# A change to a kernel

A Trainium2 kernel in raw Bass. Each change is traced through the code before it is run; then its result is given, and at the end why.

## The inputs

From the reference program:

~~~python
D_MODEL = 1024
BATCH = 1
SEQ = 512
DEPTH = 4
CHUNK = 64
N_MIXERS = 3
CONV_A_WIDTH = 31
CONV_C_WIDTH = 3
SGU_BLOCK = 128
SGU_HEADS = 8
SGU_WIDTH = 2 * D_MODEL
SGU_GROUP = SGU_WIDTH // SGU_HEADS
D_FF = -(-8 * D_MODEL // (3 * 256)) * 256
D_PLE = 256
ALPHA = (2 * DEPTH) ** 0.25
BETA = (8 * DEPTH) ** -0.25
LN_EPS = 1e-5
N_A = (DEPTH + 2) // 3
N_B = (DEPTH + 1) // 3
N_C = DEPTH // 3
kernel_name = "interleaved_conv_sgu_shortconv_deepnorm_trunk"
_drawn_inputs = setup_inputs
def setup_inputs(seed: int = 0) -> dict:
    key = jax.random.key(seed)
    ks = jax.random.split(key, 32)
    f32 = jnp.float32
    def nrm(k, shape, scale):
        return jax.random.normal(k, shape, f32) * scale
    D, E = D_MODEL, SGU_WIDTH
    return {
        "x": nrm(ks[0], (BATCH, SEQ, D), 1.0),
        "p": nrm(ks[1], (DEPTH, BATCH, SEQ, D_PLE), 1.0),
        "a_w_pw1": nrm(ks[2], (N_A, D, 2 * D), D ** -0.5),
        "a_b_pw1": nrm(ks[3], (N_A, 2 * D), 0.02),
        "a_w_dw": nrm(ks[4], (N_A, CONV_A_WIDTH, D), CONV_A_WIDTH ** -0.5),
        "a_b_dw": nrm(ks[5], (N_A, D), 0.02),
        "a_ln_g": 1.0 + nrm(ks[6], (N_A, D), 0.02),
        "a_ln_b": nrm(ks[7], (N_A, D), 0.02),
        "a_w_pw2": nrm(ks[8], (N_A, D, D), BETA * D ** -0.5),
        "b_w_in": nrm(ks[9], (N_B, D, 2 * E), D ** -0.5),
        "b_b_in": nrm(ks[10], (N_B, 2 * E), 0.02),
        "b_ln_g": 1.0 + nrm(ks[11], (N_B, E), 0.02),
        "b_ln_b": nrm(ks[12], (N_B, E), 0.02),
        "b_w_s": nrm(ks[13], (N_B, SGU_HEADS, SGU_BLOCK, SGU_BLOCK), SGU_BLOCK ** -0.5),
        "b_b_s": 1.0 + nrm(ks[14], (N_B, SGU_HEADS, SGU_BLOCK), 0.02),
        "b_w_out": nrm(ks[15], (N_B, E, D), BETA * E ** -0.5),
        "c_w_in": nrm(ks[16], (N_C, D, 3 * D), D ** -0.5),
        "c_w_conv": nrm(ks[17], (N_C, CONV_C_WIDTH, D), CONV_C_WIDTH ** -0.5),
        "c_w_out": nrm(ks[18], (N_C, D, D), BETA * D ** -0.5),
        "ln1_g": 1.0 + nrm(ks[19], (DEPTH, D), 0.02),
        "ln1_b": nrm(ks[20], (DEPTH, D), 0.02),
        "ln2_g": 1.0 + nrm(ks[21], (DEPTH, D), 0.02),
        "ln2_b": nrm(ks[22], (DEPTH, D), 0.02),
        "ffn_w_gate": nrm(ks[23], (DEPTH, D, D_FF), D ** -0.5),
        "ffn_w_up": nrm(ks[24], (DEPTH, D, D_FF), D ** -0.5),
        "ffn_w_down": nrm(ks[25], (DEPTH, D_FF, D), BETA * D_FF ** -0.5),
        "ple_w_gate": nrm(ks[26], (DEPTH, D, D), D ** -0.5),
        "ple_w_proj": nrm(ks[27], (DEPTH, D_PLE, D), D_PLE ** -0.5),
        "ple_norm_g": 1.0 + nrm(ks[28], (DEPTH, D), 0.02),
    }
def setup_inputs(seed=0):
    import zlib
    import numpy as np
    out = dict(_drawn_inputs(seed))
    spreads = {}
    factors = {'a_b_pw1': 8.0,
     'a_b_dw': 8.0,
     'a_ln_g': 54.896,
     'a_ln_b': 55.532,
     'b_b_in': 8.0,
     'b_ln_g': 64.0,
     'b_ln_b': 64.0,
     'b_b_s': 64.0,
     'ple_norm_g': 3.228,
     'ln1_g': 3.374,
     'ln1_b': 3.429,
     'ln2_g': 3.327,
     'ln2_b': 3.459}
    for name, (base, spread) in spreads.items():
        noise = np.random.default_rng([zlib.crc32(name.encode()), seed]).standard_normal(out[name].shape)
        drawn = base * np.exp(spread * noise) if base else spread * noise
        out[name] = __import__('jax').numpy.asarray(drawn.astype(out[name].dtype))
    for name, factor in factors.items():
        out[name] = (out[name] * factor).astype(out[name].dtype)
    return out
~~~

## The kernel

This version passes the check below. Parts that the changes do not touch are left out, as marked.

~~~python
from contextlib import ExitStack
import concourse.bass as bass
from concourse import mybir
ALU = mybir.AluOpType
ACT = mybir.ActivationFunctionType
F32 = mybir.dt.float32
F32R = mybir.dt.float32r
P = 128
BANK = 512
D_MODEL = 1024
SEQ = 512
DEPTH = 4
CHUNK = 64
X_PIECES = ((0, 1), (1, 1), (2, 2), (4, 2), (6, 2))
TAPS_A = 31
# ... lines 16 to 22 left out
K_SHARED = 6
SHARED = 2
PHASED = ((4, 0), (5, 0), (3, K_SHARED), (6, 0))
TILE_ROWS = P // 2
# ... lines 27 to 34 left out
DT = D_MODEL // P
FT = D_FF // P
# ... lines 37 to 39 left out
UK = 2
RING = 6
TILES = 4
LEAD = 4
HALF = SEQ // 2
SKEW = 4
AHEAD = RING - SKEW
PLAIN = 2
PAIRS = D_FF // P - 2 * PLAIN
# ... lines 49 to 54 stand in the diff
        self.tail_g, self.whole = g, None
    def used(self, ku):
        return self.mark + ku + 1 if ku < self.units - 1 else self.end()
    def tile(self, j):
        return self.mark + self.units - 1 + j + 1
    def end(self):
        return self.mark + self.units - 1 + TILES
class Stage:
    def __init__(self, kind, layer, k_tiles):
        self.kind, self.layer, self.k_tiles = kind, layer, k_tiles
        self.groups = []
        self.src0 = self.gate0 = self.prod0 = self.norm = self.apply = self.out0 = None
def plan():
    stages, freed = [], {}
    at = {"unit": 0, "g": 0, "mark": 0, "x": DT, "gate": 0, "prod": 0, "halves": 0, "apply": 0, "whole": 0, "pair": 0}
    def stage(kind, layer, k_tiles, n_groups, source=DT, skip=None, first=0):
# ... lines 71 to 75 left out
        for i in range(first, first + n_groups):
            at["g"] += i == skip
            grp = Group(s, i, at["g"], at["unit"], PAIR_UNITS if kind == "ffn_pairs" else k_tiles // UK, at["mark"])
# ... lines 79 to 112 left out
    def write(s, tiles=DT):
        s.out0 = at["x"]
        at["x"] += tiles
    for layer in range(DEPTH):
# ... lines 117 to 124 left out
        elif layer % 3 == 1:
            table_g = at["g"]
            freed[table_g] = ("rowsum_saved", 1)
            at["g"] += 1
            stage("sgu_v", layer, DT, 4).table_g = table_g
# ... lines 130 to 132 left out
            for q, g in enumerate(s.mix_g):
# ... lines 134 to 159 left out
def trunk(nc, ins, out):
    stages, totals, freed = plan()
    by_kind = {}
    for s in stages:
        by_kind[s.kind, s.layer] = s
    ctx = ExitStack()
    with ctx:
        base = [nc.sbuf_base]
        def sb(name, words, dt=F32):
            at = -(-base[0] // 32) * 32
            base[0] = at + 4 * words
# ... lines 171 to 180 stand in the diff
        sb("a_end", TILE_ROWS)
        a_f32 = also("a_f32", 2 * DT * SEQ, F32, a_at)
        a_blocks = also("a_blocks", 2 * DT * SEQ + TILE_ROWS, F32R, a_at)
        h_hi, h_at = sb("h_hi", FT * SEQ, F32R)
        h_lo, _ = sb("h_lo", FT * SEQ, F32R)
        h_f32 = also("h_f32", 2 * FT * SEQ, F32, h_at)
        tmp, tmp_at = sb("tmp", 6 * SEQ)
        sums_lo = also("sums_lo", 2 * SEQ, F32R, tmp_at + 4 * 4 * SEQ)
        mean, mean_at = sb("mean", SEQ)
        var, _ = sb("var", SEQ)
        mean_var = also("mean_var", 2 * SEQ, F32R, mean_at)
        pair_sums = also("pair_sums", 2 * SEQ, F32, mean_at)
        rstd, rstd_at = sb("rstd", SEQ)
# ... lines 194 to 208 stand in the diff
            return tiles(t, m, n, width).rearrange("p (n s) -> p n s", n=n)
        def many(ap, n):
            return ap.rearrange("p (o w) -> p o w", o=1).broadcast_to([P, n, ap.shape[1]])
        def bank(g, j, n=1):
            b = (g % 2) * TILES + j
            return psum[:, b * BANK:(b + n) * BANK]
        def banks3(g, j, n):
            return bank(g, j, n).rearrange("p (n s) -> p n s", n=n)
        def hcol(ap, h):
            return ap[:, h * HALF:(h + 1) * HALF]
# ... lines 219 to 226 left out
        def half_bank(s, h, i):
            if s.kind == "conv_in":
                return bank(s.taps_g + 1, 2 + i)
            return bank(s.groups[-1].tail_g + 1, 2 * h + i)
# ... lines 231 to 246 left out
        HL = FT
# ... lines 248 to 251 left out
        PROJ, PROJ_SQ = DT, 0
        V_BIAS, ROW_SUM, B_S, W_T, W_S = HL + 10, HL + 14, HL + 16, HL + 18, HL + 20
        def u_tile(f):
            return (8 + f, h_hi, 8 + f) if f < FT - 8 else (HL + 8 + f - (FT - 8), h_lo, 8 + f - (FT - 8))
        p_raw = tile3(a_f32, 2, 2).rearrange("p n s -> p (n s)")
        pt_hi, pt_lo = tiles(a_hi, 4, 2), tiles(a_hi, 6, 2)
        x_in = a_f32[:, 0:TT * D_MODEL]
        v = a_f32[:, 0:TT * SGU_WIDTH].rearrange("p (t e) -> p t e", t=TT)
# ... lines 260 to 265 left out
        SPLIT_TILES = [m for m, _ in PHASED] + [DT - 1]
# ... lines 267 to 281 left out
        SHARED_AT = (TAPS_A + 1) * TILE_ROWS
# ... lines 283 to 322 left out
        def pair_slots(u):
# ... lines 324 to 327 left out
            slots = [(first + WORK * (n % WORK - 1) + i) % RING for i in range(WORK)]
            return hi_u[slots[0]][:, 0:3 * HALF], hi_u[slots[1]], hi_u[slots[2]], hi_f32[slots[2]]
# ... lines 330 to 344 left out
        def out_sb(m0, n):
            half, c = m0 // TILES, m0 % TILES * P
            return tile3(a_f32, TT * half, TT)[:, :, c:c + n * P]
# ... lines 348 to 365 left out
        def work_freed(u):
# ... lines 367 to 369 left out
            return pe_done, used[s.groups[0].unit - (RING - WORK + 1, 1)[n - 1]]
        def hi_freed(u):
            for s in stages:
                if s.kind == "ffn_pairs" and 0 <= u - s.groups[-1].unit - PAIR_UNITS < RING:
# ... lines 374 to 376 left out
        def slot_freed(u):
            return pe_done, used[u - RING]
        def sem(name):
            return ctx.enter_context(nc.semaphore(name))
        raw_landed = [sem(f"raw_landed{r}") for r in range(RING)]
# ... lines 382 to 419 left out
        half_stats = sem("half_stats")
# ... lines 421 to 488 left out
            def add(self, ins_):
                ins_.then_inc(self.s, 1)
                self.n += 1
# ... lines 492 to 518 left out
        def _(sp):
            def load(u, parts):
                if u >= RING:
                    sp.wait_ge(*slot_freed(u))
                dst = raw_u[u % RING].rearrange("p (a n) -> p a n", a=UK)
                for to, view in parts:
                    sp.dma_start(dst[to], view).then_inc(raw_landed[u % RING], 16)
            def parts_of(s, grp, k0):
                rows, whole = slice(k0, k0 + UK), slice(None)
                if s.kind == "ffn_in":
                    both = [ins[name][s.layer].rearrange("(a p) n -> p a n", p=P) for name in ("ffn_w_gate", "ffn_w_up")]
                    return [((whole, whole, slice(256 * i, 256 * (i + 1))),
                             view[:, rows, 256 * grp.index:256 * (grp.index + 1)]) for i, view in enumerate(both)]
                view, columns = w_src(s)
                starts = [c + step * grp.index for c, step in columns]
                if len(starts) == 2:
                    return [((whole, whole, slice(256 * i, 256 * (i + 1))), view[:, rows, c:c + 256])
                            for i, c in enumerate(starts)]
                return [((whole, i), view[:, k0 + i, starts[0]:starts[0] + BANK]) for i in range(UK)]
            def load_pair(s, grp, ku):
                u, f = grp.unit + ku, SPLIT_AT + grp.index
                sp.wait_ge(*slot_freed(u))
                dst = raw_u[u % RING].rearrange("p (i k n) -> p i k n", i=2, k=TILES)
                for i, name in enumerate(("ffn_w_gate", "ffn_w_up")):
                    view = ins[name][s.layer].rearrange("(k e p) n -> p e k n", e=PAIR_UNITS, p=P)
                    sp.dma_start(dst[:, i], view[:, ku, :, f * P:(f + 1) * P])\
                      .then_inc(raw_landed[u % RING], 16)
# ... lines 546 to 573 left out
            for s in stages:
                for grp in s.groups:
                    for ku in range(grp.units):
# ... lines 577 to 594 left out
                        load(u, parts_of(s, grp, ku * UK))
                        if grp.unit + ku == RING - 1:
# ... lines 597 to 605 left out
            for part, (m0, n) in enumerate(OUT_PARTS):
# ... lines 607 to 611 left out
        def _(pool):
            pool.memset(ident[:, :], 0.0).then_inc(const_ready, 1)
            pool.memset(ones[:, :], 1.0 / D_MODEL).then_inc(const_ready, 1)
# ... lines 615 to 625 left out
        def _(pe):
            pe.wait_ge(const_ready, 3)
            def turn_x(m):
                pe.wait_ge(x_landed[next(c for c, (m0, n) in enumerate(X_PIECES) if m0 <= m < m0 + n)], 16)
                if m >= TILES:
                    pe.wait_ge(xf_ready, m - TILES + 1)
                for t in range(TT):
                    last = pe.transpose(bank(1, m % TILES)[:, t * P:(t + 1) * P],
                                        x_in[:, t * D_MODEL + m * P:t * D_MODEL + (m + 1) * P], ident[:, :])
                last.then_inc(x_t_done, 1)
            def turn_rows():
                pe.wait_ge(row_landed, 16 * N_ROW_DMAS)
                pe.wait_ge(xf_ready, DT)
                for r in range(ROW_TILES):
                    k = min(P, N_ROWS - r * P)
                    pe.transpose(psum[:, TILES * BANK + r * P:TILES * BANK + r * P + k],
# ... lines 642 to 649 left out
            def operands(slot, a, j, hi, lo, by_token):
                if by_token:
                    return (*(x[:, j * P:(j + 1) * P] for x in (hi, lo)),
                            *(x[slot][:, a * BANK:(a + 1) * BANK] for x in (hi_u, lo_u)))
                return (*(x[slot][:, a * BANK + j * P:a * BANK + (j + 1) * P] for x in (hi_u, lo_u)), hi, lo)
            def unit_by_k(s, grp, ku, waits, last=None, between=None):
                slot, by_token = (grp.unit + ku) % RING, s.kind == "sgu_v"
                first = grp.unit == 0
                for a in range(UK):
                    if first and ku == 0:
                        pe.wait_ge((first_lo, lo_ready)[a], 1)
                    if first and a == 1:
                        turn_x((ku + 1) * UK)
                        turn_x((ku + 1) * UK + 1)
                    k = ku * UK + a
# ... lines 665 to 678 left out
                    for j in range(TILES):
# ... lines 680 to 682 left out
                        done = pe.matmul(bank(grp.g, j), st_hi, mv_hi, start=False, stop=(ku == last and a == UK - 1),
# ... lines 684 to 687 left out
            def unit_by_tile(s, grp, ku, waits):
                slot, by_token = (grp.unit + ku) % RING, s.kind == "sgu_v"
                if grp.unit == 0:
                    turn_rows()
                if waits:
                    pe.wait_ge(x_ready, s.src0 + (ku + 1) * UK)
                for j in range(TILES):
                    for a in range(UK):
                        k = ku * UK + a
# ... lines 697 to 699 left out
                        done = pe.matmul(bank(grp.g, j), st_hi, mv_hi, start=False, stop=(a == UK - 1), skip_group_check=by_tiles(grp))
                    done.then_inc(pe_done, 1)
            def source(s, k):
# ... lines 703 to 707 left out
                if s.kind == "mixer_out" and s.layer % 3 == 1:
                    _, t, m = u_tile(k)
                    return uf_hi(k), tiles(t, m)
                if s.kind == "ple_proj":
                    return tiles(pt_hi, k), tiles(pt_lo, k)
                return tiles(a_hi, k), tiles(a_lo, k)
            def centre(s):
                pe.wait_ge(ysum_ready, s.layer // 3 + 1)
# ... lines 716 to 725 stand in the diff
                for w, x in ((0, 1), (1, 0), (0, 0)):
                    for r in range(2):
                        moving = conv_split(n, x)[r * TILE_ROWS:(r + 1) * TILE_ROWS, at:at + HALF]
                        last = pe.matmul(phase_bank(s, n, r)[:, 0:HALF], block_pair(n, e, w, r), moving,
                                         start=(e == PHASED[n][1] and (w, x) == (0, 1)),
                                         stop=(e == TAPS_A and (w, x) == (0, 0)))
                return last
# ... lines 733 to 737 left out
            def conv_taps(s):
# ... lines 739 to 741 left out
                for n, (m, k0) in enumerate(PHASED):
# ... lines 743 to 751 left out
                    for e in range(k0, TAPS_A + 1):
# ... lines 753 to 755 left out
                        last = phase_tap(s, n, e)
# ... lines 757 to 759 left out
                    last.then_inc(taps_done, 1)
                pe.wait_ge(conv_lo_ready, len(SPLIT_TILES) * (c + 1))
                pe.wait_ge(phase_out, len(PHASED) * c + len(PHASED) - 1)
                for h in range(2):
                    o = hcol(taps_bank(s, h), h)
                    for part, (k0, k1) in enumerate(LAST_PARTS):
                        if h == 0:
                            pe.wait_ge(diag_ready, n_diags * c + n_diag + part + 1)
                        for k in range(k0, k1):
                            last = last_tap(k, o, h)
                            if h == 1 and k == TAPS_LAST:
                                conv_stats(s, 0)
                    last.then_inc(taps_done, 1)
            def centre_half(s, h):
# ... lines 774 to 776 left out
                pe.matmul(hcol(centre_bank(s, h), 0), ones_r[:, :], hcol(ysum, h),
                          start=True, stop=True).then_inc(y_centred, 1)
            def stats_half(s, h):
                sum_z, sum_sq = hcol(half_bank(s, h, 0), 0), hcol(half_bank(s, h, 1), 0)
                if h == 0:
                    if s.groups[-1].whole is not None:
                        pe.wait_ge(z_whole, 2 * s.groups[-1].whole + 2)
                    pe.wait_ge(half_sums, 3 * s.norm + 1)
# ... lines 785 to 801 stand in the diff
                o = hcol(bank(grp.g, j), h) if by_tiles(grp) else hcol(bank(grp.tail_g, 2 * h + j // 2), j % 2)
                return pe.matmul(o, w, hcol(mv, h), start=start, stop=stop, skip_group_check=True)
            def starts(grp, k, j, h):
                first = k == (UK * (grp.units - SKEW) if grp.whole is not None else 0)
                return first and (h == 0 if by_tiles(grp) else j % 2 == 0)
            def half_by_k(s, grp, ku, h, normed=None, between=None):
                slot = (grp.unit + ku) % RING
                for a in range(UK):
                    k = ku * UK + a
# ... lines 811 to 813 left out
                    for j in range(TILES):
                        half_term(grp, slot, a, j, h, lo_u, hi, start=starts(grp, k, j, h))
                        half_term(grp, slot, a, j, h, hi_u, hi)
                    if normed is not None:
                        pe.wait_ge(half_lo, TILES * (2 * normed.apply + h) + k // 2 + 1)
                    for j in range(TILES):
                        done = half_term(grp, slot, a, j, h, hi_u, lo)
# ... lines 821 to 823 left out
            def half_by_tile(s, grp, ku, h, signal, normed=None):
                slot = (grp.unit + ku) % RING
                if normed is not None:
                    pe.wait_ge(half_hi, DT * (2 * normed.apply + h) + (ku + 1) * UK)
                    pe.wait_ge(half_lo, TILES * (2 * normed.apply + h) + ku + 1)
                for j in range(TILES):
                    for a in range(UK):
                        hi, lo = source(s, ku * UK + a)
                        half_term(grp, slot, a, j, h, lo_u, hi)
                        half_term(grp, slot, a, j, h, hi_u, lo)
                        done = half_term(grp, slot, a, j, h, hi_u, hi, stop=(a == UK - 1))
                    done.then_inc(signal, 1)
            def last_group(s, grp):
                whole = grp.units - SKEW
                for ku in range(whole):
                    pe.wait_ge(*lo_of_unit(grp.unit + ku))
                    unit_by_k(s, grp, ku, False, last=whole - 1)
# ... lines 841 to 890 left out
            def turn_out(part):
# ... lines 892 to 895 left out
                for m in range(m0, m0 + n):
                    g, c = out_bank(m)
                    pe.wait_ge(upd_ready, DT * (DEPTH - 1) + m + 1)
                    for t in range(TT):
                        last = pe.transpose(bank(g, t)[:, c * P:(c + 1) * P],
                                            xf[:, m * SEQ + t * P:m * SEQ + (t + 1) * P], ident[:, :])
                last.then_inc(out_t_done, 1)
# ... lines 903 to 925 left out
            def pair(s, grp):
# ... lines 927 to 929 left out
                for ku in range(PAIR_UNITS):
# ... lines 931 to 933 left out
                    x_hi, s_hi, s_lo, _ = pair_slots(u)
                    x_lo = lo_u[u % RING][:, HALF:4 * HALF]
                    own = lambda i: (piece(x_hi, i), piece(x_lo, i))
                    added = lambda i: (piece(s_hi, i), piece(s_lo, i))
                    for at, w, y in ((0, own(1), (0, 0)), (2, own(2), (1, 0)), (3, added(2), 2), (5, added(0), 0),
                                     (6, added(1), 1), (1, added(3), (1, 1)), (4, own(0), 3)):
                        o = piece(bank(grp.g, 0, TILES), at)
                        for a in range(UK):
# ... lines 942 to 945 left out
                            else:
                                y_hi, y_lo = (hcol(tiles(x, TILES * y[0] + k), y[1]) for x in (a_hi, a_lo))
# ... lines 948 to 950 left out
                            done = pe.matmul(o, w_hi_k, y_hi, start=False, stop=(ku == PAIR_UNITS - 1 and a == UK - 1),
# ... lines 952 to 954 left out
            def embed(s):
# ... lines 956 to 958 left out
                for k in range(2):
                    o = bank(s.groups[0].g + 1, k)
                    for t in range(TT):
                        last = pe.transpose(o[:, t * P:(t + 1) * P],
                                            p_raw[:, t * D_PLE + k * P:t * D_PLE + (k + 1) * P], ident[:, :])
                    last.then_inc(pt_done, 1)
            def turn_mix(s):
                take_half(s.table_g)
                pe.wait_ge(sgu_landed, 48)
                for h in range(SGU_HEADS):
                    last = pe.transpose(bank(s.table_g, 0, 2)[:, h * P:(h + 1) * P],
                                        tiles(h_f32, W_S, 2)[:, h * P:(h + 1) * P], ident[:, :])
                last.then_inc(ws_t_done, 1)
# ... lines 972 to 978 stand in the diff
                take_half(g)
                pe.wait_ge(v_ready, TT)
                for f in range(TILES * q, TILES * (q + 1)):
                    head = f * P // (SGU_WIDTH // SGU_HEADS)
                    for t in range(TT):
                        last = pe.matmul(bank(g, f % TILES)[:, t * P:(t + 1) * P], v[:, t, f * P:(f + 1) * P],
                                         tiles(h_f32, W_T, 2)[:, head * P:(head + 1) * P], start=True, stop=True)
                    last.then_inc(mix_done, 1)
# ... lines 987 to 1034 left out
        def _(act):
            own = Steps(act, act_step)
            def load_first(a, landed):
                view, columns = w_src(stages[0])
                dst = raw_u[0].rearrange("p (a n) -> p a n", a=UK)
                for i, (c, _) in enumerate(columns):
# ... lines 1041 to 1044 left out
            def split(u):
                act.wait_ge(raw_landed[u % RING], 32 * (u // RING + 1))
                if hi_freed(u):
                    act.wait_ge(*hi_freed(u))
                act.copy(hi_u[u % RING], raw_u[u % RING]).then_inc(hi_ready, 1)
            split_end = [0]
            def pair_hi(u):
                x_hi, s_hi, _, sums = pair_slots(u)
                act.wait_ge(raw_landed[u % RING], 32 * (u // RING + 1))
                if pair_unit(u)[1]:
                    act.wait_ge(*work_freed(u))
                act.copy(x_hi, raw_u[u % RING][:, HALF:4 * HALF]).then_inc(pair_x_hi, 1)
# ... lines 1057 to 1063 left out
            act.copy(ones_r[:, :], ones[:, :]).then_inc(prm_ready, 1)
            act.wait_ge(first_landed, 32)
            act.copy(hi_u[0][:, 0:BANK], raw_u[0][:, 0:BANK]).then_inc(first_hi, 1)
            for m in range(DT):
                if m == 1:
                    act.wait_ge(raw_landed[0], 32)
                    act.copy(hi_u[0][:, BANK:2 * BANK], raw_u[0][:, BANK:2 * BANK]).then_inc(hi_ready, 1)
                    split_end[0] = 1
                if m and m % UK == 0:
                    split_to(m // UK + 1)
                act.wait_ge(xf_ready, m + 1)
                act.copy(tiles(h_hi, m), tiles(xf, m)).then_inc(x_hi_ready, 1)
            split_to(RING)
            act.wait_ge(prm_t_done, ROW_TILES)
            act.copy(prm[:, 0:N_ROWS], psum[:, TILES * BANK:TILES * BANK + N_ROWS]).then_inc(prm_ready, 1)
# ... lines 1079 to 1088 stand in the diff
                c, (m, k0) = s.layer // 3, PHASED[n]
                act.activation(tap_block(n, k, 0), rep, ACT.Copy, scale=col("a_w_dw", c * TAPS_A + k, m))
                ins_ = act.activation(tap_block(n, k, 1), rep, ACT.Copy, scale=taps_lo[:, k * DT + m:k * DT + m + 1])
                if k + 1 in (phase_part(n), TAPS_A):
                    ins_.then_inc(diag_ready, 1)
            def split_with_diags(s, u):
                split_to(u + 1)
# ... lines 1096 to 1141 left out
            def conv_last_square(s, h):
# ... lines 1143 to 1145 left out
                act.activation(hcol(tiles(tmp, 3), h), hcol(tiles(h_f32, CONV_Y + DT - 1), h), ACT.Square).then_inc(sq_ready, 1)
# ... lines 1147 to 1149 left out
            def half_centre(s, h):
                act.wait_ge(y_centred, 2 * s.norm + h + 1)
                act.activation(hcol(mean, h), hcol(centre_bank(s, h), 0), ACT.Copy, scale=2.0)\
# ... lines 1153 to 1162 left out
            def half_moments(s, h):
                at = hcol(half_bank(s, h, 0), h if s.kind == "conv_in" else 0)
                act.wait_ge(half_stats, 2 * (2 * s.apply + h) + 1)
                act.activation(hcol(var, h), at, ACT.Square).then_inc(half_mean, 1)
                act.copy(hcol(mean, h), at).then_inc(half_mean, 1)
            def half_root(s, h):
                act.wait_ge(half_var, 2 * s.apply + h + 1)
                act.activation(hcol(var, h), hcol(var, h), ACT.Sqrt).then_inc(half_std, 1)
            def half_affine_pair(s, h, q):
# ... lines 1172 to 1174 left out
                func = ACT.Silu if conv else ACT.Identity
                act.wait_ge(half_norm, TILES * e + q + 1)
                for m in (2 * q, 2 * q + 1):
                    t, i = normed_tile(s, m)
                    act.activation(hcol(tiles(a_hi, m), h), hcol(tiles(t, i), h), func,
                                   bias=col(name + "_b", vec, m), scale=col(name + "_g", vec, m))\
                        .then_inc(half_hi, 1)
                for m in (2 * q, 2 * q + 1):
                    t, i = normed_tile(s, m)
                    act.wait_ge(half_hi, DT * e + m + 1)
                    act.activation(hcol(tiles(t, i), h), hcol(tiles(t, i), h), func,
# ... lines 1186 to 1224 left out
            def plain_gate(s, grp):
                act.wait_ge(pe_done, grp.tile(1))
                if grp.index == 0:
                    act.activation(by_halves(tmp, 2 * (grp.g % 2)), pair_banks(grp.g, 0), ACT.Silu).then_inc(gate_ready, 1)
                else:
                    act.activation(tiles(tmp, 2 * (grp.g % 2), 2), bank(grp.g, 0, 2), ACT.Silu).then_inc(gate_ready, 1)
# ... lines 1231 to 1238 left out
            def pairs_gate(s, p):
                act.wait_ge(pair_out, PAIRS * s.layer + p + 1)
                gate = tiles(pair_work(p), 1)
                act.activation(gate, gate, ACT.Silu, scale=-1.0).then_inc(pair_gate, 1)
# ... lines 1243 to 1272 left out
            def epilogue(s, grp):
                g = grp.g
                if s.kind == "conv_in":
# ... lines 1276 to 1282 left out
                    if grp.index == 3:
                        act.wait_ge(pe_done, s.groups[-1].end())
                        for t in (h_hi, h_lo):
                            for z in range(2):
                                no_block(t, z * (TAPS_A + 1) * TILE_ROWS)
                            last = no_block(t, SHARED_AT + (TAPS_A - K_SHARED + 1) * TILE_ROWS)
                        last.then_inc(no_blocks, 1)
# ... lines 1290 to 1331 left out
                if s.kind == "sgu_v":
                    act.wait_ge(vsum_ready, grp.index + 1)
                    vq = v[:, :, grp.index * BANK:(grp.index + 1) * BANK]
                    act.activation(vq, vq, ACT.Gelu_apprx_tanh).then_inc(gelu_v, 1)
                    if grp.index == 3:
                        act.wait_ge(vvar_ready, 1)
                        act.activation(small[:, 104:108], small[:, 104:108], ACT.Sqrt).then_inc(vstd_ready, 1)
# ... lines 1339 to 1356 left out
            def proj_squares(s, i):
                act.wait_ge(proj_freed, 2 * s.layer + i + 1)
                act.activation(tiles(a_f32, PROJ_SQ + TILES * i, 4), tiles(a_f32, PROJ + TILES * i, 4), ACT.Square)\
                    .then_inc(proj_sq, 1)
            def mixer_out(s):
                first, last = s.groups
                if s.layer % 3 == 0:
                    split_to(last.unit + AHEAD)
# ... lines 1365 to 1369 left out
                    split_to(last.unit + last.units + AHEAD)
# ... lines 1371 to 1373 left out
                for h in range(2):
                    half_centre(s, h)
                    if last.units == SKEW:
                        split_more()
                    half_first_squares(s, h)
                split_to(last.unit + last.units + AHEAD)
# ... lines 1380 to 1392 left out
            def ffn_out_last(s):
# ... lines 1394 to 1401 left out
                act.activation(var[:, :], var[:, :], ACT.Sqrt).then_inc(rms_std, 1)
# ... lines 1403 to 1434 left out
        def _(dve):
# ... lines 1436 to 1440 left out
            def weight_lo(u):
                dve.wait_ge(hi_ready, u + 1)
                dve.tensor_tensor(lo_u[u % RING], raw_u[u % RING], hi_u[u % RING].bitcast(F32), ALU.subtract)\
# ... lines 1444 to 1450 left out
            def pair_lo(u, between=()):
# ... lines 1452 to 1454 left out
                raw4 = raw_u[u % RING]
                between = list(between) + [None] * 4
                dve.wait_ge(raw_landed[u % RING], 32 * (u // RING + 1))
# ... lines 1458 to 1469 left out
                dve.tensor_tensor(piece(lo_u[u % RING], 1, 3), piece(raw4, 1, 3), x_hi.bitcast(F32), ALU.subtract)\
# ... lines 1471 to 1499 left out
            def first_weight_lo(a, ready, done):
                dve.wait_ge(ready, 1)
                part = slice(a * BANK, (a + 1) * BANK)
                dve.tensor_tensor(lo_u[0][:, part], raw_u[0][:, part], hi_u[0][:, part].bitcast(F32), ALU.subtract)\
                   .then_inc(done, 1)
            for m in range(0, DT, UK):
                for i in range(m, m + UK):
# ... lines 1507 to 1511 left out
                lo_to(m // UK + 1)
                for i in range(m, m + UK):
# ... lines 1514 to 1517 left out
            lo_to(RING)
# ... lines 1519 to 1526 left out
            def conv_evict(s, h):
                z, o = tiles(h_f32, CONV_Y + DT - 1), taps_bank(s, h)
                dve.wait_ge(taps_done, (len(PHASED) + 2) * (s.layer // 3) + len(PHASED) + 1 + h)
                dve.tensor_tensor(hcol(z, h), hcol(o, h), hcol(z, h), ALU.add).then_inc(z_ready, 1)
# ... lines 1531 to 1547 left out
            def conv_sums_of(s):
                c = s.layer // 3
                y = lambda m, n: tiles(h_f32, CONV_Y + m, n)
                sum_z, sum_sq, both = tiles(tmp, 5), tiles(tmp, 4), tiles(tmp, 4, 2)
# ... lines 1552 to 1563 left out
                own.add(dve.tensor_tensor(sum_z, sum_sq, sum_z, ALU.add))
# ... lines 1565 to 1568 left out
                own.add(dve.tensor_tensor(sum_z, sum_z, y(6, 1), ALU.add))
# ... lines 1570 to 1573 left out
                own.add(dve.tensor_tensor(sum_sq, tiles(h_f32, 0), tiles(h_f32, 1), ALU.add))
                own.settle()
                dve.tensor_tensor(sum_sq, sum_sq, tiles(h_f32, TILES + 2), ALU.add).then_inc(part_summed, 1)
                dve.wait_ge(part_summed, c + 1)
            def conv_last_sums(s, h):
                c = s.layer // 3
                sum_z, sum_sq = hcol(tiles(tmp, 5), h), hcol(tiles(tmp, 4), h)
                own.settle()
                dve.wait_ge(z_ready, 6 * c + 5 + h)
                dve.tensor_tensor(sum_z, sum_z, hcol(tiles(h_f32, CONV_Y + DT - 1), h), ALU.add).then_inc(conv_sums, 1)
                dve.wait_ge(sq_ready, 4 * c + 3 + h)
                dve.tensor_tensor(sum_sq, sum_sq, hcol(tiles(tmp, 3), h), ALU.add).then_inc(conv_sums, 1)
# ... lines 1586 to 1612 left out
            def enter_half(s, grp, h):
# ... lines 1614 to 1623 left out
                dve.tensor_tensor(hcol(ysum, h), hcol(tiles(tmp, 4), h), hcol(tiles(tmp, 5), h), ALU.add)\
                   .then_inc(y_ready, 1)
            def last_enter(s, grp):
# ... lines 1627 to 1631 left out
                for h in range(2):
                    own.add(dve.tensor_tensor(tile3h(tmp, 4, 2, h), tile3h(xf, 0, 2, h), tile3h(xf, 2, 2, h), ALU.add))
                    own.settle()
                    dve.tensor_tensor(hcol(ysum, h), hcol(tiles(tmp, 4), h), hcol(tiles(tmp, 5), h), ALU.add)\
                       .then_inc(y_ready, 1)
            def half_centre(s, h):
                dve.wait_ge(centre_kept, 2 * s.norm + h + 1)
                z = tile3h(xf, 0, 4, h)
                dve.tensor_tensor(z, z, many(hcol(mean, h), 4), ALU.subtract).then_inc(z_centred, 1)
                z = tile3h(xf, 4, 4, h)
                own.add(dve.scalar_tensor_tensor(z, z, ALPHA, many(hcol(mean, h), 4), ALU.mult, ALU.subtract))
            def half_first_sums(s, h):
# ... lines 1644 to 1646 left out
                t4, t5 = hcol(tiles(tmp, 4), h), hcol(tiles(tmp, 5), h)
# ... lines 1648 to 1651 left out
                dve.tensor_tensor(t4, hcol(tiles(tmp, 0), h), hcol(tiles(tmp, 1), h), ALU.add)\
# ... lines 1653 to 1662 left out
            def half_sums_of(s, h):
                n = s.norm
                t4, t5 = hcol(tiles(tmp, 4), h), hcol(tiles(tmp, 5), h)
                dve.wait_ge(first_summed, 2 * n + h + 1)
                for j in range(TILES if h == 0 else 0):
                    dve.wait_ge(z_pair, 4 * n + 2 * h + j // 2 + 1)
                    own.settle()
                    ins_ = dve.tensor_tensor(t5, t5, hcol(tiles(xf, TILES + j), h), ALU.add)
                    own.add(ins_) if j < 3 else ins_.then_inc(half_sums, 1)
                if h == 1:
                    dve.wait_ge(z_pair, 4 * n + 4)
                    dve.tensor_tensor(tile3h(pair_sums, 0, 2, h), tile3h(xf, TILES, 2, h), tile3h(xf, TILES + 2, 2, h), ALU.add)\
# ... lines 1675 to 1678 left out
                own.add(dve.tensor_tensor(t4, t4, hcol(tiles(tmp, 0), h), ALU.add))
                own.settle()
                dve.tensor_tensor(t4, t4, hcol(tiles(tmp, 1), h), ALU.add).then_inc(half_sums, 1)
            def half_less_mean(s, h, q):
                z = normed_pair(s, q, h)
                own.add(dve.tensor_tensor(z, z, many(hcol(mean, h), 2), ALU.subtract))
            def half_root(s, h):
# ... lines 1686 to 1688 left out
                dve.wait_ge(half_stats, 2 * e + 2)
                dve.scalar_tensor_tensor(hcol(var, h), hcol(half_bank(s, h, 1), h if s.kind == "conv_in" else 0), EPS, hcol(var, h),
# ... lines 1691 to 1693 left out
                own.add(dve.reciprocal(hcol(rstd, h), hcol(var, h)))
            def half_scale(s, h, q):
# ... lines 1696 to 1699 left out
                dve.tensor_tensor(z, z, many(hcol(rstd, h), 2), ALU.mult).then_inc(half_norm, 1)
# ... lines 1701 to 1757 left out
            def mixer_out(s):
                first, last = s.groups
                if s.layer % 3 == 0:
                    enter_half(s, first, 0)
                    half_centre(s, 0)
                    lo_to(last.unit + last.units)
# ... lines 1764 to 1766 left out
                    last_finish(s, last)
                    return
                lo_to(last.unit + LEAD - 1)
                last_enter(s, first)
                lo_to(last.unit + LEAD)
# ... lines 1772 to 1774 left out
                if last.units > SKEW:
                    half_first_sums(s, 1)
                    lo_to(last.unit + last.units + AHEAD)
                last_finish(s, last)
# ... lines 1779 to 1803 left out
            def rms_sum(s):
                sq = PROJ_SQ
                dve.wait_ge(proj_sq, 2 * s.layer + 2)
                own.add(dve.tensor_tensor(tiles(a_f32, sq, 4), tiles(a_f32, sq, 4), tiles(a_f32, sq + 4, 4), ALU.add))
                own.settle()
                own.add(dve.tensor_tensor(tiles(a_f32, sq, 2), tiles(a_f32, sq, 2), tiles(a_f32, sq + 2, 2), ALU.add))
                own.settle()
                dve.tensor_tensor(tiles(a_f32, sq), tiles(a_f32, sq), tiles(a_f32, sq + 1), ALU.add).then_inc(rms_sums, 1)
            def rms_scale(s):
# ... lines 1813 to 1817 left out
                pr = three(tiles(a_f32, PROJ, DT), DT)
# ... lines 1819 to 1824 left out
            def proj_out(s, i):
                dve.wait_ge(pe_done, s.groups[i].end())
                dve.tensor_copy(tiles(a_f32, PROJ + TILES * i, 4), bank(s.groups[i].g, 0, 4)).then_inc(proj_freed, 1)
# ... lines 1828 to 1931 left out
            def epilogue(s, grp):
# ... lines 1933 to 1994 left out
                if s.kind == "sgu_v":
                    q = grp.index
                    vq = v[:, :, q * BANK:(q + 1) * BANK]
                    if q == 0:
                        dve.wait_ge(sgu_landed, 48)
                        dve.wait_ge(rowsum_done, 1)
                        dve.tensor_scalar(tiles(h_f32, ROW_SUM, 2), bank(s.table_g, 2, 2), float(D_MODEL), None,
# ... lines 2002 to 2007 left out
                    for t in range(TT):
                        own.add(dve.bn_stats(small[:, t * 24 + q * 6:t * 24 + q * 6 + 6], v[:, t, q * BANK:(q + 1) * BANK]))
# ... lines 2010 to 2015 left out
                if s.kind == "ple_gate":
                    by_tile = s is stages[-1] and grp.index == 1
                    for j in range(TILES + 1):
                        m = TILES * grp.index + j
                        if j < TILES:
                            dve.wait_ge(gate_ready, s.gate0 + 2 * grp.index + (j if by_tile else j // 2) + 1)
                            own.add(dve.scalar_tensor_tensor(tiles(tmp, j), tiles(a_f32, PROJ + m),
# ... lines 2023 to 2028 left out
            def sgu_norm():
                own.settle()
                mv = small[:, 96:104].rearrange("p (t c) -> p t c", t=TT)
                for t in range(TT):
                    own.add(dve.bn_aggr(small[:, 96 + 2 * t:98 + 2 * t], small[:, t * 24:(t + 1) * 24]))
                own.settle()
                dve.tensor_scalar(small[:, 104:108], mv[:, :, 1], EPS, None, ALU.add).then_inc(vvar_ready, 1)
                dve.wait_ge(vstd_ready, 1)
                own.add(dve.reciprocal(small[:, 108:112], small[:, 104:108]))
                own.settle()
                own.add(dve.scalar_tensor_tensor(small[:, 112:116], mv[:, :, 0], -1.0, small[:, 108:112],
                                                 ALU.mult, ALU.mult))
                own.settle()
                for t in range(TT):
                    dve.tensor_scalar(v[:, t, :], v[:, t, :], small[:, 108 + t:109 + t], small[:, 112 + t:113 + t],
# ... lines 2044 to 2057 left out
            def sgu_gate(s, first, end):
                own.settle()
                def gated_lo(f):
                    _, low, m = u_tile(f)
# ... lines 2062 to 2120 left out
~~~

## The check

Each version is built for the chip and then run in the instruction-level simulator with its race detector on. The run must end, and the outputs must be finite and agree with the reference within bounds. A version can fail by a data race, a semaphore race, a deadlock, NaN or inf, wrong values, a read of memory that it has not written, or a refusal by the build. The simulator fills memory that was never written with NaN and refuses most reads of bytes that still belong to an earlier tile. The race detector takes semaphore waits and drains, with what follows from them, as order. Queue order serves between TensorE's matmuls and transposes, except in the row-tile case below; on another engine it does not order a compute instruction's write after an earlier compute instruction's read, whatever the distance. It also counts as data races, when nothing orders them, two engines on one PSUM bank and 32-partition quadrant, reads included; two matmuls from different row tiles of one tiling mode into one bank and quadrant; and two Pool instructions in which different Q7 cores both read or both write the same 16 partitions, the cores being counted from each operand's start partition. A wait on an engine's compute instruction covers its earlier compute instructions. Most reads of SBUF or PSUM bytes last written under another tensor's name are refused, padding included.

## Change 1, to the kernel above

~~~diff
--- before.py
+++ after.py
@@ -49,6 +49,8 @@
 PAIR_UNITS = 2
 SPLIT_AT = 2 * PLAIN
 WORK = 3
+RAW_SHIFT = (0, 8, 16, 24, 40, 48)
+HI_SHIFT = (20, 28, 36, 44, 60, 68)
 class Group:
     def __init__(self, stage, index, g, unit, units, mark):
         self.stage, self.index, self.g, self.unit, self.units, self.mark = stage, index, g, unit, units, mark
@@ -171,10 +173,10 @@
             return nc.alloc_sbuf_tensor_at(name, [P, words], dt, offset=at), at
         def also(name, words, dt, at):
             return nc.alloc_sbuf_tensor_at(name, [P, words], dt, offset=at)
-        raw, raw_at = sb("raw", RING * UK * BANK)
-        w_lo = also("w_lo", RING * UK * BANK, F32R, raw_at)
-        w_hi, hi_at = sb("w_hi", RING * UK * BANK, F32R)
-        w_hi_f32 = also("w_hi_f32", RING * UK * BANK, F32, hi_at)
+        raw, raw_at = sb("raw", RING * UK * BANK + 48)
+        w_lo = also("w_lo", RING * UK * BANK + 48, F32R, raw_at)
+        w_hi, hi_at = sb("w_hi", RING * UK * BANK + 80, F32R)
+        w_hi_f32 = also("w_hi_f32", RING * UK * BANK + 80, F32, hi_at)
         xf, _ = sb("xf", DT * SEQ)
         a_hi, a_at = sb("a_hi", DT * SEQ, F32R)
         a_lo, _ = sb("a_lo", DT * SEQ, F32R)
@@ -194,15 +196,16 @@
         ysum = also("ysum", SEQ, F32R, rstd_at)
         prm, _ = sb("prm", ROW_TILES * P)
         ident, _ = sb("ident", P)
-        ones, _ = sb("ones", P)
-        ones_r, _ = sb("ones_r", P, F32R)
+        ones, ones_at = sb("ones", P)
+        ones_r = also("ones_r", P, F32R, ones_at)
         small, _ = sb("small", 128)
         assert base[0] <= nc.sbuf_usable_end, (base[0], nc.sbuf_usable_end)
+        ones_f = ones_r[:, :].bitcast(F32)
         psum = ctx.enter_context(nc.psum_tensor("psum", [P, 8 * BANK], F32))
-        raw_u = [raw[:, r * UK * BANK:(r + 1) * UK * BANK] for r in range(RING)]
-        hi_f32 = [w_hi_f32[:, r * UK * BANK:(r + 1) * UK * BANK] for r in range(RING)]
-        hi_u = [w_hi[:, r * UK * BANK:(r + 1) * UK * BANK] for r in range(RING)]
-        lo_u = [w_lo[:, r * UK * BANK:(r + 1) * UK * BANK] for r in range(RING)]
+        def slots(t, shift):
+            return [t[:, r * UK * BANK + at:(r + 1) * UK * BANK + at] for r, at in enumerate(shift)]
+        raw_u, lo_u = slots(raw, RAW_SHIFT), slots(w_lo, RAW_SHIFT)
+        hi_f32, hi_u = slots(w_hi_f32, HI_SHIFT), slots(w_hi, HI_SHIFT)
         def tiles(t, m, n=1, width=SEQ):
             return t[:, m * width:(m + n) * width]
         def tile3(t, m, n, width=SEQ):
@@ -716,10 +719,10 @@
                 pe.matmul(bank(s.taps_g + 1, 0), ones_r[:, :], ysum[:, :], start=True, stop=True).then_inc(centre_done, 1)
             def conv_stats(s, h):
                 pe.wait_ge(conv_sums, 4 * (s.layer // 3) + 2 * h + 1)
-                pe.matmul(hcol(half_bank(s, h, 0), h), ones[:, :], hcol(tiles(tmp, 5), h), start=True, stop=True)\
+                pe.matmul(hcol(half_bank(s, h, 0), h), ones_f, hcol(tiles(tmp, 5), h), start=True, stop=True)\
                     .then_inc(half_stats, 1)
                 pe.wait_ge(conv_sums, 4 * (s.layer // 3) + 2 * h + 2)
-                pe.matmul(hcol(half_bank(s, h, 1), h), ones[:, :], hcol(tiles(tmp, 4), h), start=True, stop=True)\
+                pe.matmul(hcol(half_bank(s, h, 1), h), ones_f, hcol(tiles(tmp, 4), h), start=True, stop=True)\
                     .then_inc(half_stats, 1)
             def phase_tap(s, n, e):
                 at = e % 2 * (CW // 2) + e // 2
@@ -785,17 +788,17 @@
                 else:
                     pe.wait_ge(first_summed, 2 * s.norm + 2)
                     pe.wait_ge(z_pair, 4 * s.norm + 4)
-                last = pe.matmul(sum_z, ones[:, :], hcol(tiles(tmp, 5), h), start=True, stop=(h == 0))
+                last = pe.matmul(sum_z, ones_f, hcol(tiles(tmp, 5), h), start=True, stop=(h == 0))
                 if h == 1:
                     pe.wait_ge(z_added, s.norm + 1)
                     for j in range(2):
-                        last = pe.matmul(sum_z, ones[:, :], hcol(tiles(pair_sums, j), h), start=False, stop=(j == 1))
+                        last = pe.matmul(sum_z, ones_f, hcol(tiles(pair_sums, j), h), start=False, stop=(j == 1))
                 last.then_inc(half_stats, 1)
                 pe.wait_ge(half_sums, 3 * s.norm + h + 2)
-                pe.matmul(sum_sq, ones[:, :], hcol(tiles(tmp, 4), h), start=True, stop=True).then_inc(half_stats, 1)
+                pe.matmul(sum_sq, ones_f, hcol(tiles(tmp, 4), h), start=True, stop=True).then_inc(half_stats, 1)
             def rms_sum(s):
                 pe.wait_ge(rms_sums, s.layer + 1)
-                pe.matmul(bank(s.groups[-1].g + 1, 2), ones[:, :], tiles(a_f32, PROJ_SQ), start=True, stop=True)\
+                pe.matmul(bank(s.groups[-1].g + 1, 2), ones_f, tiles(a_f32, PROJ_SQ), start=True, stop=True)\
                     .then_inc(rms_done, 1)
             def half_term(grp, slot, a, j, h, st, mv, start=False, stop=False):
                 w = st[slot][:, a * BANK + j * P:a * BANK + (j + 1) * P]
@@ -972,7 +975,7 @@
             def mix_rows(s):
                 pe.wait_ge(ws_t_ready, 1)
                 for i in range(2):
-                    last = pe.matmul(bank(s.table_g, 2 + i), ones[:, :], tiles(h_f32, W_T + i), start=True, stop=True)
+                    last = pe.matmul(bank(s.table_g, 2 + i), ones_f, tiles(h_f32, W_T + i), start=True, stop=True)
                 last.then_inc(rowsum_done, 1)
             def mix(s, q):
                 g = s.mix_g[q]
@@ -1079,10 +1082,10 @@
             act.wait_ge(prm_ready, 2)
             def load_silu():
                 own.settle()
-                own.add(act.activation(small[:, 121:122], ones[:, 0:1], ACT.Silu))
+                own.add(act.activation(small[:, 121:122], ones_f[:, 0:1], ACT.Silu))
             def load_sqrt():
                 own.settle()
-                own.add(act.activation(small[:, 120:121], ones[:, 0:1], ACT.Sqrt))
+                own.add(act.activation(small[:, 120:121], ones_f[:, 0:1], ACT.Sqrt))
             def no_block(t, at):
                 return act.activation(t[:, at:at + TILE_ROWS], rep, ACT.Copy, scale=0.0)
             def block_tap(s, n, k):
~~~

### Trace

1. The hunks in order.
 - Constants: `RAW_SHIFT` = 0, 8, 16, 24, 40, 48 and `HI_SHIFT` = 20, 28, 36, 44, 60, 68, in words.
 - Allocation: `raw`/`w_lo` grow by 48 words, `w_hi`/`w_hi_f32` by 80 words.
 - `ones_r` loses its own space and sits on the bytes of `ones`. `ones_f` is `ones_r` bitcast to F32. `raw_u`, `lo_u`, `hi_f32` and `hi_u` come from `slots(t, shift)`.
 - PE: `conv_stats`, `stats_half`, `rms_sum` and `mix_rows` take `ones_f` as stationary operand. Their PSUM outputs and semaphores stay.
 - ACT: `load_silu` and `load_sqrt` read `ones_f[:, 0:1]`.

2. Space. `raw` adds 48 * 4 = 192 bytes and `w_hi` adds 80 * 4 = 320 bytes, 512 in all. Dropping the separate `ones_r` returns 128 * 4 = 512 bytes. `sb` rounds starts to 32 bytes; 192 and 320 are both multiples of 32, so no new rounding gap arises. `base[0]` after `small` is the value it had before, and the assert on `nc.sbuf_usable_end` sees the same number.

3. Slot bounds. With UK * BANK = 1024 words, the raw slots are [0, 1024), [1032, 2056), [2064, 3088), [3096, 4120), [4136, 5160), [5168, 6192). The tensor has 6144 + 48 = 6192 words, so slot 5 ends exactly at its edge. The hi slots run [20, 1044), [1052, 2076), [2084, 3108), [3116, 4140), [4156, 5180), [5188, 6212), inside 6144 + 80 = 6224. The shifts never decrease, so no two slots overlap.

4. Do the aliased views still agree? `raw_u` and `lo_u` take the same `RAW_SHIFT`, so `tensor_tensor(lo_u, raw_u, hi_u.bitcast(F32), subtract)` still writes exactly over its first input. `hi_f32` and `hi_u` share `HI_SHIFT`, so the sums returned by `pair_slots` as `hi_f32[slots[2]]` cover the same words as `hi_u[slots[2]]`. Had the two lists differed within a pair, slot r could spill into a neighbour; they do not.

5. Do consumers stay within one slot? `load` rearranges `raw_u[u % RING]` as `(a n)` with a = 2, n = 512. `load_pair` uses i = 2, k = 4, n = 128: 1024 words. `operands` takes at most a * 512 + 3 * 128 + 128 = 1024. `pair_slots` takes `[:, 0:3 * HALF]`, 768 words; `lo_u[...][:, HALF:4 * HALF]` ends at 1024. `load_first` and the first `act.copy` calls use slot 0, whose raw shift is 0 and hi shift 20, both through the lists. Every printed access goes through the lists, so the gap words (for example raw 1024 to 1031) are neither written nor read. Definitions such as `piece` are left out and are not guessed at.

6. Alignment. A shift of 20 words is 80 bytes, and all the others are multiples of 4 bytes too. The Trainium skill's SBUF page asks for a start at a multiple of the element size, 4 bytes here, so each operand is legal.

7. Does the helper's name clash? Inside `pair_slots`, `slots = [...]` is a local list, used there only as `slots[0]`, `slots[1]`, `slots[2]`. The outer `slots` function is called immediately after its definition. No printed line mistakes one for the other.

8. Bytes of `ones`. Pool writes `ones` through `pool.memset(ones[:, :], 1.0 / D_MODEL)`. ACT then does `act.copy(ones_r[:, :], ones[:, :]).then_inc(prm_ready, 1)`: input and output are the same 128 words in the same order. The read is under the name that wrote them. The write relabels them `ones_r`, so any later matmul or activation read through `ones` here would be refused. The printed later reads were in `conv_stats` (two), `stats_half` (three), `rms_sum`, `mix_rows`, `load_silu` and `load_sqrt`; all now use `ones_f`, which belongs to `ones_r`. None is missed among the printed lines.

9. Value. 1/1024 is a power of two, so its mantissa is zero and reducing it to F32R leaves it exact. The fp32 matmuls that read `ones_f` get the same number, and both operands are F32 (`tmp`, `pair_sums`, `a_f32`, `h_f32`), so no type mix is introduced.

10. Is the Pool write ordered before the ACT overwrite? The copy's input was already Pool's memset, needing a wait on `const_ready`; that line lies in an omitted stretch before the copy. The new write lands on bytes the same instruction reads, so the order that makes the input valid also orders the overwrite after the memset. Whether an omitted Pool instruction also reads `ones` is not visible.

11. Is PE ordered after the ACT write? Formerly its `const_ready` wait of 3 covered Pool's memset; now the last writer is ACT. The copy precedes `first_hi` and every `hi_ready` increment printed after it. DVE's `first_weight_lo` waits on its `ready` semaphore, and `weight_lo` on `hi_ready`, before signalling the lo halves; PE waits `(first_lo, lo_ready)[a]` at its very first unit. A wait on ACT's later instruction covers its earlier copy, so the chain ACT copy, ACT split, DVE low, PE unit 0 exists. The first `ones_f` matmul, `conv_stats` in layer 0, comes after that unit and also behind `conv_sums`. Earlier PE work consists of transposes using `ident`, so no PE read of `ones` meets the overwrite.

12. ACT's own reads. Queue order alone does not make a read after a write safe. `act.wait_ge(prm_ready, 2)` needs both the `ones_r` copy and the `prm` copy, and stands before `load_silu` and `load_sqrt` can be called. That wait settles the read of `ones_f[:, 0:1]`.

13. Remaining matmuls. `mix_rows` waits `ws_t_ready`, `rms_sum` waits `rms_sums`, `stats_half` waits `half_sums`; all are issued on PE after unit 0, and `ones_r` is never rewritten in printed lines. `ones_f` is a [128, 128] access pattern with unit step, the same shape as before.

14. Weighing. The space total is unchanged, slots are disjoint and in bounds, and paired views keep equal shifts. The riskiest new access is PE's `ones_f` read in `conv_stats`, whose writer is now ACT; the unit-0 line `pe.wait_ge((first_lo, lo_ready)[a], 1)` closes it through DVE's wait on ACT. What remains open is an omitted user of `ones` or of `raw`/`w_hi` outside the lists. The forecast is that the version passes.

Verdict before the run: it passes the check (chance of passing: 88 in 100).

### Result

The version passed the check. It also gave the right result on a Trainium2 chip.

## Why change 1 passed

A near version read memory that it had not written, or went out of bounds:

~~~text
RuntimeError: Attempt to read data for sbuf tensor ones_72 (id: 29) accessed memory that's potentially conflicting with
  - ones_r_73 (line 175, 
~~~

From that version to this one:

~~~diff
--- before.py
+++ after.py
@@ -201,4 +201,5 @@
         small, _ = sb("small", 128)
         assert base[0] <= nc.sbuf_usable_end, (base[0], nc.sbuf_usable_end)
+        ones_f = ones_r[:, :].bitcast(F32)
         psum = ctx.enter_context(nc.psum_tensor("psum", [P, 8 * BANK], F32))
         def slots(t, shift):
@@ -719,8 +720,8 @@
             def conv_stats(s, h):
                 pe.wait_ge(conv_sums, 4 * (s.layer // 3) + 2 * h + 1)
-                pe.matmul(hcol(half_bank(s, h, 0), h), ones[:, :], hcol(tiles(tmp, 5), h), start=True, stop=True)\
+                pe.matmul(hcol(half_bank(s, h, 0), h), ones_f, hcol(tiles(tmp, 5), h), start=True, stop=True)\
                     .then_inc(half_stats, 1)
                 pe.wait_ge(conv_sums, 4 * (s.layer // 3) + 2 * h + 2)
-                pe.matmul(hcol(half_bank(s, h, 1), h), ones[:, :], hcol(tiles(tmp, 4), h), start=True, stop=True)\
+                pe.matmul(hcol(half_bank(s, h, 1), h), ones_f, hcol(tiles(tmp, 4), h), start=True, stop=True)\
                     .then_inc(half_stats, 1)
             def phase_tap(s, n, e):
@@ -788,15 +789,15 @@
                     pe.wait_ge(first_summed, 2 * s.norm + 2)
                     pe.wait_ge(z_pair, 4 * s.norm + 4)
-                last = pe.matmul(sum_z, ones[:, :], hcol(tiles(tmp, 5), h), start=True, stop=(h == 0))
+                last = pe.matmul(sum_z, ones_f, hcol(tiles(tmp, 5), h), start=True, stop=(h == 0))
                 if h == 1:
                     pe.wait_ge(z_added, s.norm + 1)
                     for j in range(2):
-                        last = pe.matmul(sum_z, ones[:, :], hcol(tiles(pair_sums, j), h), start=False, stop=(j == 1))
+                        last = pe.matmul(sum_z, ones_f, hcol(tiles(pair_sums, j), h), start=False, stop=(j == 1))
                 last.then_inc(half_stats, 1)
                 pe.wait_ge(half_sums, 3 * s.norm + h + 2)
-                pe.matmul(sum_sq, ones[:, :], hcol(tiles(tmp, 4), h), start=True, stop=True).then_inc(half_stats, 1)
+                pe.matmul(sum_sq, ones_f, hcol(tiles(tmp, 4), h), start=True, stop=True).then_inc(half_stats, 1)
             def rms_sum(s):
                 pe.wait_ge(rms_sums, s.layer + 1)
-                pe.matmul(bank(s.groups[-1].g + 1, 2), ones[:, :], tiles(a_f32, PROJ_SQ), start=True, stop=True)\
+                pe.matmul(bank(s.groups[-1].g + 1, 2), ones_f, tiles(a_f32, PROJ_SQ), start=True, stop=True)\
                     .then_inc(rms_done, 1)
             def half_term(grp, slot, a, j, h, st, mv, start=False, stop=False):
@@ -975,5 +976,5 @@
                 pe.wait_ge(ws_t_ready, 1)
                 for i in range(2):
-                    last = pe.matmul(bank(s.table_g, 2 + i), ones[:, :], tiles(h_f32, W_T + i), start=True, stop=True)
+                    last = pe.matmul(bank(s.table_g, 2 + i), ones_f, tiles(h_f32, W_T + i), start=True, stop=True)
                 last.then_inc(rowsum_done, 1)
             def mix(s, q):
@@ -1082,8 +1083,8 @@
             def load_silu():
                 own.settle()
-                own.add(act.activation(small[:, 121:122], ones[:, 0:1], ACT.Silu))
+                own.add(act.activation(small[:, 121:122], ones_f[:, 0:1], ACT.Silu))
             def load_sqrt():
                 own.settle()
-                own.add(act.activation(small[:, 120:121], ones[:, 0:1], ACT.Sqrt))
+                own.add(act.activation(small[:, 120:121], ones_f[:, 0:1], ACT.Sqrt))
             def no_block(t, at):
                 return act.activation(t[:, at:at + TILE_ROWS], rep, ACT.Copy, scale=0.0)
~~~

The change puts `ones_r = also("ones_r", P, F32R, ones_at)` on the bytes of `ones`, and `act.copy(ones_r[:, :], ones[:, :])` then rewrites all 128 words under the name `ones_r`. The check's rule decides the case: most reads of bytes last written under another tensor's name are refused. The near version still read `ones[:, :]` in the statistics, RMS and row-sum matmuls and `ones[:, 0:1]` in `load_silu` and `load_sqrt`. Its message names exactly that pair: a read of `ones_72` conflicting with `ones_r_73`. Which of those reads came first is not printed.

`ones_f = ones_r[:, :].bitcast(F32)` keeps the FP32 type but belongs to the tensor that wrote last, and every later printed reader of `ones` now takes it; `centre` and `centre_half` read `ones_r` directly, as before. The value survives: `1.0 / D_MODEL` is 2^-10, so rounding to F32R should lose nothing.

Order holds too. PE's first unit waits on `(first_lo, lo_ready)[a]`; `first_weight_lo` waits on its `ready` before it signals, likely on ACT's `first_hi`, which ACT issues after the copy. ACT's own reads follow `act.wait_ge(prm_ready, 2)`.

The shifted slots are disjoint and in bounds: the last raw slot ends at 6192 of 6192 words, the last hi slot at 6212 of 6224. Space is level: 192 + 320 bytes added, 512 returned.

The trace in hindsight. The forecast was right. Step 8 decided it: it named the relabelling by the copy and listed each printed reader now on `ones_f`, the very fault of the near version. Steps 11 and 12 closed the order. Step 10 rested on a left-out wait for the ACT copy, step 11 on the left-out call that passes `first_weight_lo` its `ready` semaphore, and step 5 on the unseen `piece`. The pass settles these, and the open doubt about an omitted reader of `ones`, for the simulator; the separate chip run gave the right result.

To carry over. When a tensor is laid over another's bytes and a copy rewrites them under the new name, list every later reader of the old name and check that each goes through the last writer's tensor, by a bitcast if the type must stay. Check as well that each reading engine is ordered after the new writer.
